# A change to a kernel

A Trainium2 kernel in raw Bass. Each change is traced through the code before it is run; then its result is given, and at the end why.

## The inputs

From the reference program:

~~~python
D_MODEL = 1024
BATCH = 1
SEQ = 1024
DEPTH = 1
DEC_BATCH = 8
DEC_SEQ = 1
PAST_LEN = 2048
PAGE_SIZE = 128
N_HEADS = 8
N_KV_HEADS = 2
GQA = N_HEADS // N_KV_HEADS
HEAD_DIM = 64
NSA_WIDTH = N_HEADS * HEAD_DIM
KV_WIDTH = 2 * N_KV_HEADS * HEAD_DIM
N_GATES = 3 * N_HEADS
CMP_LEN = 32
CMP_STRIDE = 16
CMP_RATIO = CMP_LEN // CMP_STRIDE
SEL_BLOCK = 64
N_SELECT = 16
WINDOW = 512
Q_BLOCK = 128
SSM_WIDTH = D_MODEL - NSA_WIDTH
SSM_GROUP = 16
SSM_GROUPS = SSM_WIDTH // SSM_GROUP
SSM_STATE = 64
MIX_WIDTH = NSA_WIDTH + SSM_WIDTH
IN_WIDTH = NSA_WIDTH + 3 * KV_WIDTH + N_GATES + SSM_WIDTH
D_FF = (D_MODEL * 11 // 4 + 127) // 128 * 128
CONV_W = 3
EPS = 1e-6
NEG = -1e30
BIG = 1e30
kernel_name = 'nsa_s5_hybrid_convffn_step'
~~~

The reference program's inputs, by name, type and shape:

~~~text
x_prompt: float32 [1, 1024, 1024]
x_sample: float32 [8, 1, 1024]
cache_kv_cmp: float32 [1, 160, 128, 2, 2, 64]
cache_kv_sel: float32 [1, 160, 128, 2, 2, 64]
cache_kv_win: float32 [1, 8, 512, 2, 2, 64]
state_ssm_re: float32 [1, 8, 32, 64]
state_ssm_im: float32 [1, 8, 32, 64]
state_ffn_conv: float32 [1, 8, 2, 5632]
page_table: int32 [8, 16]
norm_mix: float32 [1, 1024]
w_in: float32 [1, 1024, 1816]
pe_cmp: float32 [1, 2, 32, 64]
w_cmp: float32 [1, 2, 32, 64, 64]
ssm_a_re: float32 [1, 32, 64]
ssm_a_im: float32 [1, 32, 64]
ssm_log_dt: float32 [1, 32]
ssm_b_re: float32 [1, 32, 64, 16]
ssm_b_im: float32 [1, 32, 64, 16]
ssm_c_re: float32 [1, 32, 16, 64]
ssm_c_im: float32 [1, 32, 16, 64]
ssm_d: float32 [1, 512]
w_glu: float32 [1, 512, 1024]
b_glu: float32 [1, 1024]
w_out: float32 [1, 1024, 1024]
norm_ffn: float32 [1, 1024]
w_up: float32 [1, 1024, 5632]
conv_w: float32 [1, 3, 5632]
conv_b: float32 [1, 5632]
w_down: float32 [1, 2816, 1024]
norm_final: float32 [1024]
~~~

## The kernel

This version passes the check below. Parts that the changes do not touch are left out, as marked.

~~~python
import concourse.bass as bass
from concourse import mybir
F32 = mybir.dt.float32
F32R = mybir.dt.float32r
BF16 = mybir.dt.bfloat16
I32 = mybir.dt.int32
U32 = mybir.dt.uint32
ALU = mybir.AluOpType
ACT = mybir.ActivationFunctionType
AX = mybir.AxisListType
P = 128
D_MODEL = 1024
SEQ = 1024
# ... lines 14 to 18 left out
NH, NKV, HD = 8, 2, 64
GQA = NH // NKV
# ... lines 21 to 33 left out
WIN = 512
G, PS, GC = 32, 64, 16
# ... lines 36 to 39 left out
NF = DFF // P
SCALE = HD ** -0.5
# ... lines 42 to 50 left out
def plan(nc, k):
# ... lines 52 to 60 left out
    k.ones, o = at("ones", [P, P], F32, o)
# ... lines 62 to 79 left out
    k.qT, o = at("qT", [HD, NH, TOK], F32, o)
# ... lines 81 to 83 left out
def stage_load(nc, k):
# ... lines 85 to 96 left out
    with nc.Block() as block:
# ... lines 98 to 104 left out
        def _(pool):
            pool.memset(k.ident[:], 0.0).then_inc(const_made, 1)
            pool.memset(k.ones[:], 1.0)
# ... lines 108 to 121 left out
            pool.affine_select(out=k.seen_cmp[:], in_=k.ones[:, 0:64], compare_op=ALU.is_ge, fill=0.0,
                               base=-31, pattern=[[-SUB, 64]], channel_multiplier=1).then_inc(const_made, 1)
        @block.scalar
        def _(act):
            for n, v in enumerate((k.dram["norm_mix"][0], k.dram["norm_ffn"][0], k.dram["norm_final"], k.dram["b_glu"][0])):
# ... lines 127 to 130 left out
            for t in range(NT):
                act.wait_ge(xt_ready, 2 * t + 1)
                act.activation(k.xT[:, 0:4, t * P:t * P + P], k.ps[:, (2 * t) % 8, :].rearrange("p (a b) -> p a b", a=4),
                               ACT.Copy).then_inc(xt_act, 1)
            act.wait_ge(vt_ready, 1)
            act.activation(k.vcol[:], k.ps[:, 1, 0:32], ACT.Copy)
            act.activation(k.ccol[:], k.ps[:, 1, 32:32 + 8 * NF].rearrange("p (a b) -> p a b", a=4), ACT.Copy)
        @block.tensor
        def _(pe):
            pe.wait_ge(const_made, 3)
            for t in range(NT):
                if t % 4 == 0:
                    pe.wait_ge(x_loaded[t // 4], 16 if t == 0 else 32)
                for half in range(2):
                    if t >= 4:
                        pe.wait_ge(xt_act if half == 0 else xt_dve, t - 3)
                    for a in range(4):
                        mm = pe.transpose(k.ps[:, (2 * t + half) % 8, a * P:a * P + P],
                                          k.xtok[:, t, (4 * half + a) * P:(4 * half + a + 1) * P], k.ident[:])
# ... lines 150 to 169 left out
def stage_norm(nc, k, tag, dst, gain, tmp):
# ... lines 171 to 177 left out
    with nc.Block() as block:
# ... lines 179 to 187 left out
        def _(pe):
            for a in range(KD):
                pe.wait_ge(squared, a + 1)
                for c in range(3):
                    mm = pe.matmul(k.ps[:, c, 0:TG], k.ones[:], sq[:, a % 2, c * TG:c * TG + TG],
# ... lines 193 to 205 left out
def stage_project(nc, k):
# ... lines 207 to 220 left out
    k.stores.append(k.cmp_rows_stored)
# ... lines 222 to 225 left out
    with nc.Block() as block:
        @block.sync
        def _(sp):
# ... lines 229 to 236 left out
            for t in range(NT):
                sp.wait_ge(left_act, NQ + t + 1)
                sp.wait_ge(left_dve, NQ + t + 1)
                for n, out in enumerate(outs):
                    first = 0 if n < 2 else SEQ - WIN
                    if t * P >= first:
                        rows_to(out[0, 0, t * P - first:(t + 1) * P - first].rearrange("t a h d -> t (a h d)"),
# ... lines 244 to 246 left out
            for n, out in enumerate((k.dram["s_kv_cmp"], k.dram["s_kv_sel"], None)):
# ... lines 248 to 252 left out
        def _(pe):
            for j, (kind, t) in enumerate(JOBS):
# ... lines 255 to 258 left out
                if t == 0:
                    pe.wait_ge({"q": w_q, "kv": w_kv, "u": w_u}[kind], 16)
                for a in range(KD):
                    on = dict(start=(a == 0), stop=(a == KD - 1))
                    if kind == "q":
# ... lines 264 to 266 left out
                    elif kind == "kv":
# ... lines 268 to 277 left out
        def leave(eng, copy, half, left):
            for j, (kind, t) in enumerate(JOBS):
                bank = 4 * (j % 2)
                eng.wait_ge(projected, j + 1)
                if kind == "q":
                    ins = copy(k.qT[:, 2 * t + half].rearrange("p (c t) -> p c t", c=3),
                               k.ps[HD * half:HD * half + HD, bank:bank + 3, 0:TG])
                elif kind == "kv":
                    n = P if t < NT else NB
                    ins = copy(k.kv[0:n, t, half * KVH:(half + 1) * KVH], k.ps[0:n, bank + half, 0:KVH])
                else:
                    s = slice(half * SSMW // 2, (half + 1) * SSMW // 2)
                    src = k.ps[0:(P if t < CH else NB), bank + half, 0:256]
                    if t < CH:
                        ins = copy(k.U[:, half * G // 2:(half + 1) * G // 2, CH - 1 - t, :],
# ... lines 293 to 297 left out
        def _(act):
            leave(act, lambda o, i: act.activation(o, i, ACT.Copy), 0, left_act)
# ... lines 300 to 302 left out
    k.stores.append((rows_out, n_rows_out[0]))
# ... lines 304 to 310 left out
def stage_compress(nc, k):
# ... lines 312 to 338 left out
    with nc.Block() as block:
# ... lines 340 to 371 left out
        def _(pe):
            def turn(j, f, n):
# ... lines 374 to 388 left out
            for j in range(NB + 1):
# ... lines 390 to 394 left out
                for f in range(FILLS + 2):
                    F = FILLS * j + f
                    if f < FILLS:
# ... lines 398 to 400 left out
                        turn(j, f, n)
# ... lines 402 to 421 left out
        def _(act):
            def shift(j, n):
# ... lines 424 to 426 left out
                act.activation(k.late[:, j % 2, :, :, 0:n],
                               k.ps[HD:P, 4 + 2 * (j % 2):6 + 2 * (j % 2), 0:2 * P].rearrange("p h (x n) -> p h x n", x=2)[:, :, :, 0:n],
                               ACT.Copy).then_inc(shifted, 1)
            move(act, lambda o, i: act.activation(o, i, ACT.Copy), 0, moved_act, shift)
        @block.vector
        def _(dve):
# ... lines 433 to 440 left out
            def combine(j, n):
# ... lines 442 to 445 left out
                for c in range(4):
                    x, h = c // 2, c % 2
                    first = k.ps[0:HD, 4 + 2 * (j % 2) + h, x * P:x * P + n - 1]
                    last = k.late[:, j % 2, h, x, 1:n]
                    if j == 0:
                        for copy in range(2):
                            ins = dve.scalar_tensor_tensor(k.kcp[:, c, copy, 0:n - 1], first, k.cbias[:, x:x + 1], last,
                                                           ALU.add, ALU.add)
                    else:
                        ins = dve.scalar_tensor_tensor(k.kcs[HD * h:HD * h + HD, x, j - 1, 0:n - 1], first,
# ... lines 456 to 458 left out
def stage_prompt_compressed(nc, k):
# ... lines 460 to 467 left out
    scored = nc.alloc_semaphore("pc_scored")
# ... lines 469 to 477 left out
    with nc.Block() as block:
        @block.tensor
        def _(pe):
            for kvh in range(NKV):
                mm = pe.transpose(k.ps[:, 6, kvh * HD:kvh * HD + HD],
                                  k.kcp[:, NKV + kvh].rearrange("d c n -> d (c n)"), k.ident[0:HD, 0:HD])
            mm.then_inc(v_turned, 1)
            def scores(i):
# ... lines 486 to 488 left out
                for h in range(NH):
                    pe.matmul(k.ps[:, bank, h * 64:h * 64 + 64], k.identb[:], k.mask_cmp[:, i, :], start=True, stop=False)
                    mm = pe.matmul(k.ps[:, bank, h * 64:h * 64 + 64], k.qT[:, h, i * P:i * P + P],
                                   k.kcp[:, h // GQA, 0, :], start=False, stop=True)
                mm.then_inc(scored, 1)
            def values(i):
# ... lines 495 to 506 left out
                for h in range(NH):
                    half = slice(64 * (h % 2), 64 * (h % 2) + 64)
                    mm = pe.matmul(k.ps[:, 4 + 2 * (i % 2) + h % 2, h // 2 * HD:h // 2 * HD + HD], k.pcT[half, i % 2, h // 2, :],
                                   k.vcp[half, h // GQA, :], start=True, stop=True)
                mm.then_inc(valued, 1)
            scores(0)
            for i in range(NT):
                if i + 1 < NT:
                    scores(i + 1)
                values(i)
        @block.scalar
        def _(act):
            def keep(i):
                bank = 4 + 2 * (i % 2)
                act.activation(k.oacc[:, i].rearrange("p (a b d) -> p a b d", a=4, b=2),
                               k.ps[:, bank:bank + 2, 0:4 * HD].rearrange("p b (a d) -> p a b d", a=4),
                               ACT.Copy).then_inc(kept, 1)
            act.wait_ge(v_turned, 1)
            act.activation(k.vcp[:], k.ps[:, 6, 0:P].rearrange("p (h d) -> p h d", h=NKV), ACT.Copy).then_inc(v_turned, 1)
            act.activation(k.glog[:, 0:NT], k.kv[:, 0:NT, 3 * KVW:], ACT.Exp, scale=-1.0)
            act.activation(k.glog[0:NB, NT], k.kv[0:NB, NT, 3 * KVW:], ACT.Exp, scale=-1.0).then_inc(gated, 1)
            for i in range(NT):
                act.wait_ge(less_max, i + 1)
                if i >= 2:
                    act.wait_ge(turned, i - 1)
                act.activation(k.pc[:, i % 2], k.sc[:, i % 2], ACT.Exp, scale=SCALE).then_inc(powered, 1)
                if i >= 1:
                    act.wait_ge(valued, i)
                    keep(i - 1)
            act.wait_ge(valued, NT)
            keep(NT - 1)
        @block.vector
        def _(dve):
            link = Link(nc, dve, "pc_link")
            dve.wait_ge(gated, 1)
            link(dve.tensor_scalar(k.glog[:, 0:NT], k.glog[:, 0:NT], 1.0, None, ALU.add))
            link(dve.tensor_scalar(k.glog[0:NB, NT], k.glog[0:NB, NT], 1.0, None, ALU.add))
            dve.reciprocal(k.gates[:, 0:NT], k.glog[:, 0:NT])
            link(dve.reciprocal(k.gates[0:NB, NT], k.glog[0:NB, NT]))
            def less(i):
                dve.wait_ge(scored, i + 1)
                s = k.ps[:, i % 2, :].rearrange("p (h n) -> p h n", h=NH)
                link(dve.tensor_reduce(k.st[:, i, 0], s, AX.X, ALU.max))
                if i >= 2:
                    dve.wait_ge(powered, i - 1)
                dve.tensor_tensor(k.sc[:, i % 2], s, bc(k.st[:, i, 0], 2, 64), ALU.subtract).then_inc(less_max, 1)
            def weigh(i):
                dve.wait_ge(powered, i + 1)
                p = k.pc[:, i % 2]
                if i == 0:
                    link(dve.tensor_tensor(p, p, bc(k.seen_cmp[:], 1, NH), ALU.mult))
                link(dve.tensor_reduce(k.st[:, i, 1], p, AX.X, ALU.add))
                link(dve.tensor_scalar(k.st[:, i, 2], k.st[:, i, 1], 1e-30, None, ALU.max))
                link(dve.reciprocal(k.st[:, i, 3], k.st[:, i, 2]))
                link(dve.tensor_tensor(k.st[:, i, 1], k.st[:, i, 3], k.gates[:, i, 0::3], ALU.mult))
                dve.tensor_tensor(p, p, bc(k.st[:, i, 1], 2, 64), ALU.mult).then_inc(weighed, 1)
            def turn_out(i):
                dve.wait_ge(turned, i + 1)
                if i >= 2:
                    dve.wait_ge(valued, i - 1)
                dve.tensor_copy(k.pcT[:, i % 2], k.ps[:, 2 + i % 2, :].rearrange("p (a q) -> p a q", a=4)).then_inc(turned_out, 1)
            less(0)
            for i in range(NT):
                if i + 1 < NT:
                    less(i + 1)
                weigh(i)
                turn_out(i)
def stage_attend(nc, k):
    at = k.at
    k.kT, _ = at("kT", [P, 2, NKV, SEQ], F32R, k.off_mix)
    k.topT, _ = at("topT", [P, 2, 2 * GQA, P], F32R, k.off_q)
    k.q_up, o = at("q_up", [P, 2, GQA, P], F32R, k.off_att - 2112)
    k.q_rest, o = at("q_rest", [P, 2, GQA, P], F32R, o)
    k.v1, o = at("v1", [P, NT, 2, NKV, HD + 1], F32, o)
    k.prob_sel, o = at("prob_sel", [P, NT, GQA, P], F32, o)
    k.prob_win, o = at("prob_win", [P, WIN // P + 1, GQA, P], F32, o)
    k.k_up, _ = at("k_up", [P, 4, 4 * P], F32R, o - 8192)
    k.minus1, o = at("minus1", [P, P], F32R, o)
    k.top, o = at("top", [P, 2, 2, GQA], F32, o)
    k.norm, o = at("norm", [P, 2, 2, GQA], F32, o)
    k.part, o = at("part", [P, 2, GQA, HD], F32, o)
    probs = [k.prob_sel, k.prob_win]
    TOPT = slice(HD, HD + 2 * GQA)
    k_turned = nc.alloc_semaphore("k_turned")
    k_upper = nc.alloc_semaphore("k_upper")
# ... lines 592 to 598 stand in the diff
    powered = nc.alloc_semaphore("a_powered")
    valued = nc.alloc_semaphore("a_valued")
# ... lines 601 to 606 stand in the diff
        out = []
        for br, bl in enumerate(blocks_of(i)):
# ... lines 609 to 620 stand in the diff
                scores += 1
                while looks * n_scores < n_looks * scores:
                    ORDER.append(nxt[looks])
                    looks += 1
            if br == 0 and g:
                ORDER.append(("value", g - 1, 1))
        if g + 1 < len(GROUPS):
            ORDER.append(("turn", g + 1))
        ORDER.append(("value", g, 0))
    ORDER.append(("value", len(GROUPS) - 1, 1))
    SCORES = [step[1:] for step in ORDER if step[0] == "score"]
    VALUES = [step[1:] for step in ORDER if step[0] == "value"]
    LOOKS = [step for step in ORDER if step[0] in ("look", "turn")]
    looks_before = {step[1]: n for n, step in enumerate(LOOKS) if step[0] == "turn"}
    def scores_to(g, br):
        return max(n for n, s in enumerate(SCORES) if s[:2] == (g, br)) + 1
    def look_banks(n):
        return 2 * (n % 2)
    with nc.Block() as block:
        @block.tensor
        def _(pe):
            for c in range(4):
                src = KVW * (1 + c // 2)
                for a in range(4):
                    t = 4 * (c % 2) + a
                    mm = pe.transpose(k.ps[:, c, a * P:a * P + P], k.kv[:, t, src:src + P], k.ident[:])
                mm.then_inc(k_turned, 1)
            pe.wait_ge(k_split, 16)
            looks = scores = 0
            for kind, g, *rest in ORDER:
                i, kvh = GROUPS[g]
# ... lines 652 to 658 stand in the diff
                    masks = {i: k.mask_new, **({i - WIN // P: k.mask_old} if br else {})}
                    for h in range(nh):
                        col = h * 2 * 4 * P // nh
                        for b0, nb in runs(bl, masks):
                            for lo in range(b0, b0 + nb, 4):
                                n = min(4, b0 + nb - lo)
                                for p0, p1 in pieces(col + (lo - bl[0]) * P, n * P):
                                    out = k.ps[:, look_banks(looks) + p0 // 512, p0 % 512:p0 % 512 + p1 - p0]
                                    tok = (bl[0] * P) + p0 - col
                                    mm = pe.matmul(out, k.q_up[:, g % 2, h0 + h, :], k.kT[:, br, kvh, tok:tok + p1 - p0],
                                                   start=True, stop=b0 not in masks)
                                    if b0 in masks:
                                        mm = pe.matmul(out, k.identb[:], masks[b0][:], start=False, stop=True)
                    mm.then_inc(looked, 1)
                    looks += 1
                elif kind == "turn":
                    pe.wait_ge(reduced, looks)
                    pe.transpose(k.ps[0:2 * GQA, look_banks(looks), 0:P], k.top[:, g % 2].rearrange("p b h -> p (b h)"),
                                 k.ident[:]).then_inc(looked, 1)
                    looks += 1
                elif kind == "score":
                    br, b = rest
                    if scores >= 2:
                        pe.wait_ge(powered, scores - 1)
                    if br == 0 and b == 0:
                        pe.wait_ge(reduced, looks_before[g] + 1)
                    out = k.ps[:, 4 + scores % 2, :]
                    ks = k.kT[:, br, kvh, b * P:b * P + P]
                    mask = k.mask_old if b == i else k.mask_new if br and b == i - WIN // P else None
                    pe.matmul(out, ks, k.q_up[:, g % 2].rearrange("p h q -> p (h q)"), start=True, stop=False)
                    pe.matmul(out, ks, k.q_rest[:, g % 2].rearrange("p h q -> p (h q)"), start=False, stop=False)
                    if mask is not None:
                        pe.matmul(out, k.identb[:], bc(mask[:], 1, GQA), start=False, stop=False)
# ... lines 692 to 698 stand in the diff
                    if g:
                        pe.wait_ge(weighed, VALUES.index((g - 1, br)) + 1)
                    for h in range(GQA):
                        for b in bl:
                            mm = pe.matmul(k.ps[:, 6 + br, h * (HD + 1):(h + 1) * (HD + 1)], probs[br][:, b - bl[0], h, :],
                                           k.v1[:, b, br, kvh, :], start=(b == bl[0]), stop=(b == i))
                    mm.then_inc(valued, 1)
        @block.scalar
        def _(act):
            for c in range(4):
                act.wait_ge(k_turned, c + 1)
                act.activation(k.k_up[:, c], k.ps[:, c, :], ACT.Copy).then_inc(k_upper, 1)
                act.wait_ge(k_upper, c + 1)
# ... lines 712 to 720 stand in the diff
                act.activation(probs[br][:, b - first].rearrange("p h q -> p (h q)"), k.ps[:, 4 + n % 2, :], ACT.Exp,
# ... lines 722 to 739 stand in the diff
                dve.wait_ge(k_upper, c + 1)
                for kvh in range(NKV):
                    rows = slice(HD * kvh, HD * (kvh + 1))
                    dve.tensor_tensor(k.kT[HD:P, c // 2, kvh, 4 * P * (c % 2):4 * P * (c % 2 + 1)], k.ps[rows, c, :],
                                      k.k_up[rows, c].bitcast(F32), ALU.subtract).then_inc(k_split, 1)
            for br in range(2):
                v = KVW * (1 + br) + P
                dve.tensor_copy(k.v1[:, :, br, :, 0:HD], k.kv[:, 0:NT, v:v + P].rearrange("p t (h d) -> p t h d", h=NKV))
            dve.memset(k.topT[HD:P].bitcast(F32), 0.0)
            dve.memset(k.v1[:].rearrange("p t b h d -> p (t b h) d")[:, :, HD:HD + 1], 1.0).then_inc(v_set, 1)
            dve.wait_ge(v_set, 1)
# ... lines 751 to 757 stand in the diff
                    s = k.ps[:, look_banks(looks):look_banks(looks) + 2, :].rearrange("p a n -> p (a n)")
                    dve.tensor_reduce(k.top[:, g % 2, br, h0:h0 + nh], s.rearrange("p (h n) -> p h n", h=nh)[:, :, 0:w], AX.X, ALU.max
                                      ).then_inc(reduced, 1)
                    looks += 1
                elif kind == "turn":
                    dve.wait_ge(looked, looks + 1)
                    if g >= 2:
                        dve.wait_ge(scored, scores_to(g - 2, 1))
                    dve.tensor_tensor(k.topT[TOPT, g % 2], bc(k.ps[0:2 * GQA, look_banks(looks), 0:P], 1, 2 * GQA),
                                      bc(k.ident[0:2 * GQA, 0:2 * GQA], 2, P), ALU.mult).then_inc(reduced, 1)
                    looks += 1
                elif kind == "value":
                    br, = rest
                    dve.wait_ge(valued, values + 1)
                    o = k.ps[:, 6 + br, 0:GQA * (HD + 1)].rearrange("p (h d) -> p h d", h=GQA)
                    steps = 4 * values
                    dve.reciprocal(k.norm[:, br, 0], o[:, :, HD]).then_inc(added, 1)
                    dve.wait_ge(added, steps + 1)
                    gate = k.gates[:, i, 3 * GQA * kvh:3 * GQA * (kvh + 1)].rearrange("p (h z) -> p h z", z=3)[:, :, 1 + br]
                    dve.tensor_tensor(k.norm[:, br, 1], k.norm[:, br, 0], gate, ALU.mult).then_inc(added, 1)
                    dve.wait_ge(added, steps + 2)
                    dve.tensor_tensor(k.part[:, br], o[:, :, 0:HD], bc(k.norm[:, br, 1], 2, HD), ALU.mult).then_inc(weighed, 1)
                    dve.wait_ge(weighed, values + 1)
                    acc = k.oacc[:, i, GQA * HD * kvh:GQA * HD * (kvh + 1)].rearrange("p (h d) -> p h d", h=GQA)
                    dve.tensor_tensor(acc, k.part[:, br], acc, ALU.add).then_inc(added, 2)
                    dve.wait_ge(added, steps + 4)
                    values += 1
def runs(blocks, masks):
    out = []
    for b in blocks:
        if b not in masks and out and out[-1][0] not in masks:
            out[-1] = (out[-1][0], out[-1][1] + 1)
        else:
            out.append((b, 1))
    return out
def pieces(start, size):
    out, end = [], start + size
    while start < end:
        stop = min(end, (start // 512 + 1) * 512)
        out.append((start, stop))
        start = stop
    return out
def stage_turn_attention(nc, k):
    turned = nc.alloc_semaphore("t_turned")
    kept_act = nc.alloc_semaphore("t_kept_act")
    kept_dve = nc.alloc_semaphore("t_kept_dve")
    with nc.Block() as block:
        @block.tensor
        def _(pe):
            for i in range(NT):
                for a in range(4):
                    mm = pe.transpose(k.ps[:, i, a * P:a * P + P], k.oacc[:, i, a * P:a * P + P], k.ident[:])
                mm.then_inc(turned, 1)
        @block.scalar
        def _(act):
            for i in range(0, NT, 2):
                act.wait_ge(turned, i + 1)
                act.activation(k.mixT[:, 0:4, i * P:i * P + P], k.ps[:, i, :].rearrange("p (a q) -> p a q", a=4), ACT.Copy)
        @block.vector
        def _(dve):
            for i in range(1, NT, 2):
                dve.wait_ge(turned, i + 1)
                dve.tensor_copy(k.mixT[:, 0:4, i * P:i * P + P], k.ps[:, i, :].rearrange("p (a q) -> p a q", a=4))
class Steps:
    def __init__(self, nc, name, steps):
        self.sem, self.steps, self.base = nc.alloc_semaphore(name), steps, 0
    def mark(self, ins, step):
        ins.then_inc(self.sem, 1)
    def wait(self, eng, step):
        eng.wait_ge(self.sem, self.base + self.steps.index(step) + 1)
    def again(self):
        self.base += len(self.steps)
NH2 = NB // 2
R = NH2 * NH
SLOTS = SUB + WIN // P
def stage_sample_prepare(nc, k):
    at = k.at
    o = k.off_q + 33024 + NT * KVG * 4
    k.off_s1 = k.off_q + 0
    o = (k.off_att + 31) // 32 * 32
# ... lines 838 to 847 left out
    with nc.Block() as block:
# ... lines 849 to 876 left out
        def _(dve):
            dve.memset(k.qsm[:], 0.0).then_inc(zeroed, 1)
            dve.wait_ge(zeroed, 1)
            for kvh in range(NKV):
                hs = slice(kvh * GQA, (kvh + 1) * GQA)
                dve.tensor_copy(k.qsm[HD * kvh:HD * kvh + HD, :, hs], k.qT[:, hs, SEQ:TOK].rearrange("d h b -> d b h"))
            dve.wait_ge(kn_turned, 1)
            dve.tensor_copy(k.knT[:].rearrange("p a b -> p (a b)"), k.ps[:, 0, 0:2 * NB])
def stage_sample_attention(nc, k):
# ... lines 886 to 911 left out
    scored = nc.alloc_semaphore("s_scored")
# ... lines 913 to 921 left out
    with nc.Block() as block:
# ... lines 923 to 950 left out
        def _(pe):
            for n in range(2):
# ... lines 953 to 964 left out
                def score(F):
# ... lines 966 to 973 left out
                    mm.then_inc(scored, 1)
# ... lines 975 to 1033 left out
        def _(act):
            for n in range(2):
                for F in range(n * NH2 * FILLS, (n + 1) * NH2 * FILLS, 2):
                    act.wait_ge(turned, F + 1)
                    if F >= 4:
                        act.wait_ge(scored, F - 3)
                    act.activation(k.keyT[:, F % 4], k.ps[:, F % 4, :].rearrange("p (a q) -> p a q", a=4), ACT.Copy
                                   ).then_inc(moved_act, 1)
                vector.wait(act, "cmp max")
                scalar.mark(act.activation(k.pcs[:, 0, 0:NCMP], k.ps[0:R, 6, 0:NCMP], ACT.Exp, bias=k.ss[:, 0, 1:2], scale=SCALE,
                                           accum_out=k.ss[:, 0, 2:3]), "cmp exp")
                vector.wait(act, "sel max")
                scalar.mark(act.activation(k.sbuf[:, 0:PAST + 1], k.sbuf[:, 0:PAST + 1], ACT.Exp, bias=k.ss[:, 1, 1:2],
                                           scale=SCALE, accum_out=k.ss[:, 1, 2:3]), "sel exp")
                vector.wait(act, "win max")
                scalar.mark(act.activation(k.wbuf[:, 0:WIN + 1], k.wbuf[:, 0:WIN + 1], ACT.Exp, bias=k.ss[:, 2, 1:2],
                                           scale=SCALE, accum_out=k.ss[:, 2, 2:3]), "win exp")
# ... lines 1051 to 1055 left out
        def _(dve):
# ... lines 1057 to 1061 left out
            for n in range(2):
                def take(b):
                    dve.wait_ge(scored, FILLS * (b + 1))
                    dve.tensor_copy(k.sT[:, :, b % NH2 * NH:(b % NH2 + 1) * NH],
                                    k.ps[:, 4 + b % 2, 0:SLOTS * NH].rearrange("p (s h) -> p s h", h=NH)).then_inc(taken, 1)
                for F in range(n * NH2 * FILLS + (n * NH2 * FILLS + 1) % 2, (n + 1) * NH2 * FILLS, 2):
                    dve.wait_ge(turned, F + 1)
                    if F >= 4:
                        dve.wait_ge(scored, F - 3)
# ... lines 1071 to 1091 left out
                link(dve.tensor_reduce(k.scT[0:NCMP, 0:R // GQA], k.pcsT[0:NCMP, 0, :].rearrange("p (a g) -> p a g", g=GQA),
                                       AX.X, ALU.add))
                vector.mark(dve.tensor_copy(k.pcsT[0:NCMP, 2, :].rearrange("p (a g) -> p a g", g=GQA),
                                            bc(k.scT[0:NCMP, 0:R // GQA], 2, GQA)), "heads summed")
# ... lines 1096 to 1108 left out
                link(dve.tensor_scalar(k.imp[:, 3, 0:NSEL], k.imp[:, 3, 0:NSEL], 1.0, -NEG, ALU.subtract, ALU.mult))
# ... lines 1110 to 1118 left out
                for br, (buf, last, name) in enumerate(((k.sbuf, PAST, "sel"), (k.wbuf, WIN, "win"))):
# ... lines 1120 to 1129 left out
                for h in range(NH):
                    src = k.ps[HD * (h // GQA):HD * (h // GQA) + HD, 7, 64:64 + R].rearrange("d (b h) -> d b h", h=NH)[:, :, h]
# ... lines 1132 to 1137 left out
def cmul(link, dve, out, a, b, tmp, conj=False):
    link(dve.tensor_tensor(tmp[0], a[0], b[0], ALU.mult))
    link(dve.tensor_tensor(tmp[1], a[1], b[1], ALU.mult))
    link(dve.tensor_tensor(out[0], tmp[0], tmp[1], ALU.add if conj else ALU.subtract))
    link(dve.tensor_tensor(tmp[0], a[0], b[1], ALU.mult))
    link(dve.tensor_tensor(tmp[1], a[1], b[0], ALU.mult))
    link(dve.tensor_tensor(out[1], tmp[0], tmp[1], ALU.subtract if conj else ALU.add))
# ... lines 1145 to 1171 left out
def stage_ssm_parameters(nc, k):
# ... lines 1173 to 1193 left out
    with nc.Block() as block:
        @block.sync
        def _(sp):
# ... lines 1197 to 1199 left out
            for n, c in enumerate((k.dram["ssm_c_re"], k.dram["ssm_c_im"])):
                sp.dma_start(k.Cin[:, n], c[0].rearrange("g c p -> c g p")).then_inc(b_in, 16)
            for n, b in enumerate((k.dram["ssm_b_re"], k.dram["ssm_b_im"])):
                for g2 in range(2):
                    sp.dma_start(k.Bin[PS * g2:PS * g2 + PS, n], b[0, g2::2].rearrange("j p c -> p j c")).then_inc(b_in, 16)
            for n, h in enumerate((k.dram["state_ssm_re"], k.dram["state_ssm_im"])):
# ... lines 1206 to 1212 left out
        def _(act):
# ... lines 1214 to 1219 left out
            act.activation(k.PA[:, T1], k.PA[:, T2], ACT.Sin, scale=0.5).then_inc(sined, 1)
            act.wait_ge(formed, H_T)
            act.activation(k.h0[:].rearrange("p a b -> p (a b)"), k.ps[:, 7, 0:2 * P], ACT.Copy).then_inc(h_kept, 1)
            act.wait_ge(formed, B_T)
            for n in range(2):
                act.activation(k.BT[:, n].rearrange("p (x a) q -> p x (a q)", x=4), k.ps[:, 4 * n:4 * n + 4, :], ACT.Copy
                               ).then_inc(b_kept, 1)
            act.wait_ge(formed, KK_T)
            for g2 in range(2):
                act.activation(k.KK[:].rearrange("c (x a g) q -> c g x a q", x=4, g=2)[:, g2],
                               k.ps[0:GC, g2::2, :].rearrange("c x (a q) -> c x a q", a=4), ACT.Copy).then_inc(kk_kept, 1)
        @block.tensor
        def _(pe):
            pe.wait_ge(params, 1)
            for n, q in enumerate(SHORT):
# ... lines 1235 to 1255 left out
            for j in range(NJ):
                for g2 in range(2):
                    half = slice(PS * g2, PS * g2 + PS)
                    for n in range(2):
                        mm = pe.matmul(k.ps[0:GC, 2 * (j // 4) + g2, j % 4 * P:j % 4 * P + P], k.Bb[half, n, j],
                                       k.CW[half, n, j, 0:CH].rearrange("p s c -> p (s c)"), start=(n == 0), stop=(n == 1))
            mm.then_inc(formed, 1)
        @block.vector
        def _(dve):
# ... lines 1265 to 1284 left out
            link(dve.tensor_scalar(t(T0), t(T0), MAGIC, None, ALU.subtract))
# ... lines 1286 to 1298 left out
            link(dve.tensor_scalar(t(ZR), t(ABR), 1.0, None, ALU.subtract))
# ... lines 1300 to 1305 left out
            tt(T2, T0, T1, ALU.subtract)
# ... lines 1307 to 1324 left out
            for m in range(3):
                nxt = [k.ph[:, m % 2, n] for n in range(2)]
                cmul(link, dve, nxt, cur, cur, [B(7), B(8)])
                cur = nxt
# ... lines 1329 to 1349 left out
def stage_ssm_states(nc, k):
# ... lines 1351 to 1364 left out
    k.stores.append((ssm_out, 64))
    with nc.Block() as block:
# ... lines 1367 to 1404 left out
        def _(act):
            for x in range(8):
                act.wait_ge(uc_turned, x + 1)
                act.activation(k.uc[:, 4 * x:4 * x + 4, :].rearrange("p g n -> p (g n)"), k.ps[:, x, :], ACT.Copy).then_inc(uc_kept, 1)
            act.wait_ge(us_turned, 1)
            act.activation(k.usT[:].rearrange("c g b -> c (g b)"), k.ps[0:GC, 0, 0:G * NB], ACT.Copy).then_inc(us_kept, 1)
            act.wait_ge(ends_turned, 1)
            act.activation(k.ends[0:NJ, 1], k.ps[0:NJ, 1, 0:2 * P].rearrange("p (n q) -> p n q", n=2), ACT.Copy).then_inc(ends_kept, 1)
            act.wait_ge(ends_kept, 1)
            for n, out in enumerate((k.dram["p_ssm_re"], k.dram["p_ssm_im"])):
                act.dma_start(out[0, 0].rearrange("(j g) p -> j (g p)", g=2), k.ends[0:NJ, 1, n]).then_inc(ssm_out, 16)
            act.activation(k.ends[:, 2], k.ps[:, 2, 0:2 * P].rearrange("p (n q) -> p n q", n=2), ACT.Copy).then_inc(ends_kept, 1)
            act.wait_ge(ends_kept, 2)
            for n, out in enumerate((k.dram["s_ssm_re"], k.dram["s_ssm_im"])):
# ... lines 1419 to 1421 left out
        def _(dve):
# ... lines 1423 to 1428 left out
            for m in range(7):
# ... lines 1430 to 1432 left out
                nxt = [k.ph[:, (m + 1) % 2, n] for n in range(2)]
                cmul(link, dve, nxt, cur, cur, [k.PB[:, 7], k.PB[:, 8]])
                cur = nxt
# ... lines 1436 to 1447 left out
            link(dve.tensor_tensor(H[0], k.decay[:], H[0], ALU.subtract))
# ... lines 1449 to 1463 left out
def stage_ssm_outputs(nc, k):
# ... lines 1465 to 1479 left out
    with nc.Block() as block:
# ... lines 1481 to 1484 left out
        def _(pe):
            for x in range(4):
                for g2 in range(2):
                    for a in range(4):
                        j = 4 * x + a
                        half = slice(PS * g2, PS * g2 + PS)
                        out = k.ps[:, 2 * x + g2, a * P:a * P + P]
                        pe.matmul(out, k.uc[:, 2 * j + g2, :], k.TZ[:, 2 * j + g2, :], start=True, stop=False)
                        for n in range(2):
                            mm = pe.matmul(out, k.H[half, n, j, 0:NCH], k.CW[half, n, j, 1:].rearrange("p s c -> p (s c)"),
# ... lines 1495 to 1497 left out
            for g2 in range(2):
                for j in range(NJ):
                    half = slice(PS * g2, PS * g2 + PS)
                    out = k.ps[0:NB, g2, j * GC:j * GC + GC]
                    pe.matmul(out, k.usT[:, 2 * j + g2, :], k.K0[:, 2 * j + g2, :], start=True, stop=False)
                    for n in range(2):
                        mm = pe.matmul(out, k.h0[half, n, j::NJ], k.CW[half, n, j, 1], start=False, stop=(n == 1))
# ... lines 1505 to 1527 left out
        def _(act):
# ... lines 1529 to 1540 left out
            for t in range(0, CH, 2):
                act.wait_ge(g_turned, t + 1)
                act.activation(k.gT[:, :, t:SEQ:CH], k.ps[:, t, :].rearrange("p (a n) -> p a n", a=4), ACT.Copy).then_inc(g_act, 1)
# ... lines 1544 to 1603 left out
def stage_ffn_up(nc, k):
# ... lines 1605 to 1609 left out
    left = [nc.alloc_semaphore(f"u_left{n}") for n in range(2)]
# ... lines 1611 to 1616 left out
    k.stores.append((hist_out, 16))
    w_up = k.dram["w_up"][0].rearrange("(a p) (z f c) -> p a z f c", p=P, z=2, c=P)
    with nc.Block() as block:
# ... lines 1620 to 1648 left out
        def _(act):
# ... lines 1650 to 1652 left out
            for z in range(2):
                act.activation(k.histT[:, z * NF:(z + 1) * NF].rearrange("p f b r -> p (f b r)"), k.ps[:, 3 + 4 * z, 0:22 * 16], ACT.Copy
# ... lines 1655 to 1657 left out
            with act.Fori(0, NF // 2) as i:
                for u in range(2):
                    act.wait_ge(gated, i * 2 + (u + 1))
                    act.wait_ge(noted, i * 4 + (2 * u + 2))
                    for z in range(2):
                        act.wait_ge(product[z], i * 2 + (u + 1 + 2 * z))
                        src = k.ps[:, 4 * z:4 * z + 3, 0:TG]
                        act.activation(k.hu[:, z, 2:].rearrange("p (c t) -> p c t", c=3), src, ACT.Copy)
                        act.activation(k.cv[:, z].rearrange("p (c t) -> p c t", c=3), src, ACT.Identity,
                                       bias=k.ccol[:, 3, bass.ds(i * 2 + (u + z * NF), 1)],
                                       scale=k.ccol[:, 2, bass.ds(i * 2 + (u + z * NF), 1)]).then_inc(left[z], 1)
# ... lines 1669 to 1703 left out
def stage_ffn_down(nc, k):
# ... lines 1705 to 1711 left out
    k.stores.append((out, 32))
    NL = 2 * NF // 4
    with nc.Block() as block:
# ... lines 1715 to 1741 left out
        def _(act):
            for n in range(NL):
                act.wait_ge(turned, n + 1)
                act.activation(k.last_row[:, 4 * P * n:4 * P * (n + 1)], k.ps[0:NB + 2, 3 + 4 * (n % 2), :], ACT.Copy).then_inc(kept, 1)
# ... lines 1746 to 1756 left out
def stage_results(nc, k):
# ... lines 1758 to 1764 left out
    k.stores.append((out, 16 * (NT + 1)))
    with nc.Block() as block:
        @block.tensor
        def _(pe):
            for t in range(NT):
                for half in range(2):
                    if t >= 4:
                        pe.wait_ge(kept_dve if half else kept_act, t - 3)
                    for a in range(4):
                        mm = pe.transpose(k.ps[:, (2 * t + half) % 8, a * P:a * P + P], k.mixT[:, 4 * half + a, t * P:t * P + P], k.ident[:])
                    mm.then_inc(turned, 1)
            for half in range(2):
                pe.wait_ge(kept_dve if half else kept_act, 5)
                for a in range(4):
                    mm = pe.transpose(k.ps[0:NB, half, a * P:a * P + P], k.mixT[:, 4 * half + a, SEQ:TOK], k.ident[:])
                mm.then_inc(turned, 1)
        @block.scalar
        def _(act):
            for t in range(NT):
                act.wait_ge(turned, 2 * t + 1)
                act.activation(k.y_row[:, t, 0:512], k.ps[:, 2 * t % 8, :], ACT.Copy).then_inc(kept_act, 1)
            act.wait_ge(turned, 2 * NT + 1)
            act.activation(k.ys_row[:, 0:512], k.ps[0:NB, 0, :], ACT.Copy).then_inc(kept_act, 1)
# ... lines 1788 to 1803 left out
def build(nc, k, upto=99):
# ... lines 1805 to 1825 left out
    for n, s in enumerate(steps):
# ... lines 1827 to 1842 left out
def kernel(**inputs):
# ... lines 1844 to 1851 left out
    for name in INPUTS:
        a = _np.ascontiguousarray(inputs[name])
        arrays[f"in_{name}"] = a
        k.dram[name] = nc.dram_tensor(f"in_{name}", a.shape, _mybir.dt.from_np(a.dtype), kind="ExternalInput").ap()
    for name, shape in OUTPUTS.items():
        k.dram[name] = nc.dram_tensor(f"out_{name}", shape, _mybir.dt.float32, kind="ExternalOutput").ap()
# ... lines 1858 to 1860 left out
~~~

## The check

Each version is built for the chip and then run in the instruction-level simulator with its race detector on. The run must end, and the outputs must be finite and agree with the reference within bounds. A version can fail by a data race, a semaphore race, a deadlock, NaN or inf, wrong values, a read of memory that it has not written, or a refusal by the build. The simulator fills memory that was never written with NaN and refuses most reads of bytes that still belong to an earlier tile.

## Change 1, to the kernel above

~~~diff
--- before.py
+++ after.py
@@ -592,7 +592,7 @@
     k_split = nc.alloc_semaphore("k_split")
     v_set = nc.alloc_semaphore("v_set")
     staged = nc.alloc_semaphore("q_staged")
-    q_link = nc.alloc_semaphore("q_link")
+    q_upper = nc.alloc_semaphore("q_upper")
     looked = nc.alloc_semaphore("a_looked")
     reduced = nc.alloc_semaphore("a_reduced")
     scored = nc.alloc_semaphore("a_scored")
@@ -601,6 +601,9 @@
     weighed = nc.alloc_semaphore("a_weighed")
     added = nc.alloc_semaphore("a_added")
     GROUPS = [(i, kvh) for i in range(NT) for kvh in range(NKV)]
+    def q_of(g):
+        i, kvh = GROUPS[g]
+        return k.qT[:, GQA * kvh:GQA * (kvh + 1), i * P:i * P + P]
     def blocks_of(i):
         return [list(range(i + 1)), list(range(max(0, i - WIN // P), i + 1))]
     def looks_of(i):
@@ -609,12 +612,14 @@
             n = 1 if len(bl) > 4 else 2 if len(bl) > 2 else 4
             out += [(br, h, n) for h in range(0, GQA, n)]
         return out
-    ORDER = [("look", 0, *s) for s in looks_of(0)] + [("turn", 0)]
+    ORDER = [("split", 0)] + [("look", 0, *s) for s in looks_of(0)] + [("turn", 0)]
     for g, (i, kvh) in enumerate(GROUPS):
         nxt = [("look", g + 1, *s) for s in looks_of(GROUPS[g + 1][0])] if g + 1 < len(GROUPS) else []
         both = blocks_of(i)
         n_scores, n_looks = len(both[0]) + len(both[1]), len(nxt)
         scores = looks = 0
+        if nxt:
+            ORDER.append(("split", g + 1))
         for br in range(2):
             for b in both[br]:
                 ORDER.append(("score", g, br, b))
@@ -652,7 +657,7 @@
                 if kind == "look":
                     br, h0, nh = rest
                     if h0 == 0 and br == 0:
-                        pe.wait_ge(staged, g + 1)
+                        pe.wait_ge(staged, 2 * g + 2)
                     if looks >= 2:
                         pe.wait_ge(reduced, looks - 1)
                     bl = blocks_of(i)[br]
@@ -692,7 +697,7 @@
                     pe.matmul(out, k.minus1[HD:P, :], k.topT[HD:P, g % 2, GQA * br:GQA * (br + 1), :].rearrange("r h q -> r (h q)"),
                               start=False, stop=True).then_inc(scored, 1)
                     scores += 1
-                else:
+                elif kind == "value":
                     br, = rest
                     bl = blocks_of(i)[br]
                     pe.wait_ge(powered, scores_to(g, br))
@@ -712,9 +717,18 @@
                 for kvh in range(NKV):
                     act.activation(k.kT[0:HD, c // 2, kvh, 4 * P * (c % 2):4 * P * (c % 2 + 1)], k.k_up[HD * kvh:HD * (kvh + 1), c],
                                    ACT.Copy).then_inc(k_split, 1)
+            def upper(g):
+                if g >= 2:
+                    act.wait_ge(scored, scores_to(g - 2, 1))
+                for half in range(2):
+                    act.activation(k.q_up[HD * half:HD * half + HD, g % 2], q_of(g), ACT.Copy).then_inc(q_upper, 1)
+            act.activation(k.minus1[:], k.ones[:], ACT.Copy, scale=-1.0)
+            upper(0)
             act.wait_ge(k_split, 16)
             for n, (g, br, b) in enumerate(SCORES):
                 first = blocks_of(GROUPS[g][0])[br][0]
+                if br == 0 and b == first and g + 1 < len(GROUPS):
+                    upper(g + 1)
                 act.wait_ge(scored, n + 1)
                 if b == first and g:
                     act.wait_ge(valued, VALUES.index((g - 1, br)) + 1)
@@ -722,18 +736,11 @@
                                scale=SCALE).then_inc(powered, 1)
         @block.gpsimd
         def _(pool):
-            pool.tensor_scalar(k.minus1[:], k.ones[:], -1.0, None, ALU.mult)
-            for g, (i, kvh) in enumerate(GROUPS):
-                q = k.qT[:, GQA * kvh:GQA * (kvh + 1), i * P:i * P + P]
+            for g in range(len(GROUPS)):
+                pool.wait_ge(q_upper, 2 * g + 2)
                 if g >= 2:
                     pool.wait_ge(scored, scores_to(g - 2, 1))
-                pool.tensor_copy(k.q_up[0:HD, g % 2], q).then_inc(q_link, 1)
-                pool.wait_ge(q_link, 2 * g + 1)
-                up = k.q_up[0:HD, g % 2].bitcast(F32)
-                pool.tensor_copy(k.q_up[HD:P, g % 2], up)
-                pool.tensor_tensor(k.q_rest[0:HD, g % 2], q, up, ALU.subtract).then_inc(q_link, 1)
-                pool.wait_ge(q_link, 2 * g + 2)
-                pool.tensor_copy(k.q_rest[HD:P, g % 2], k.q_rest[0:HD, g % 2].bitcast(F32)).then_inc(staged, 1)
+                pool.tensor_tensor(k.q_rest[HD:P, g % 2], q_of(g), k.q_up[0:HD, g % 2].bitcast(F32), ALU.subtract).then_inc(staged, 1)
         @block.vector
         def _(dve):
             for c in range(4):
@@ -751,7 +758,11 @@
             looks = values = 0
             for kind, g, *rest in ORDER:
                 i, kvh = GROUPS[g]
-                if kind == "look":
+                if kind == "split":
+                    dve.wait_ge(q_upper, 2 * g + 2)
+                    dve.tensor_tensor(k.q_rest[0:HD, g % 2], q_of(g), k.q_up[0:HD, g % 2].bitcast(F32), ALU.subtract
+                                      ).then_inc(staged, 1)
+                elif kind == "look":
                     br, h0, nh = rest
                     w = len(blocks_of(i)[br]) * P
                     dve.wait_ge(looked, looks + 1)
~~~

### Trace

1. Hunks in order.
 - Semaphore `q_link` becomes `q_upper`.
 - `q_of(g)` returns the qT slice, [64, 4, 128].
 - ORDER gains `("split", 0)` first and `("split", g + 1)` at the head of each group that has a successor.
 - The PE look wait becomes `staged >= 2 * g + 2`.
 - The PE `else` becomes `elif kind == "value"`.
 - ScalarE now writes `minus1` and both halves of `q_up`, two `q_upper` increments per group.
 - GpSimd writes only `q_rest[HD:P]` and increments `staged`.
 - VectorE writes `q_rest[0:HD]` at "split" and increments `staged`.

2. Does the new ORDER entry disturb the counting helpers? SCORES, VALUES and LOOKS filter by kind, so "split" enters none of them. On PE a "split" matches no branch now that the last one is `elif kind == "value"`. VectorE has its own branch for it, and "value" was already tested by name there. The counts stand.

3. Are the operands legal? The ScalarE copies read partitions 0-63 and write 0-63 or 64-127 in SBUF, into F32R, as a rounding copy. VectorE's `tensor_tensor` has two SBUF inputs, qT and `q_up[0:HD]`, both starting at partition 0, so the different-quadrant hazard does not arise. GpSimd touches SBUF only. Its inputs start at 0 and its output at 64, and both its inputs come from ScalarE behind `pool.wait_ge(q_upper, 2 * g + 2)`. No tile grows.

4. Is `minus1` written before PE uses it? ScalarE issues it before `upper(0)`, whose copies increment `q_upper`. The Trainium skill describes ScalarE's queue as strict FIFO. GpSimd waits for `q_upper >= 2`, then increments `staged`, on which PE waits. First use is in score 0, later still. The chain holds if completions on ScalarE follow queue order.

5. Overwriting of `q_up[g % 2]`. `upper(2)` waits `scored >= scores_to(0, 1)`, so PE is done with group 0. Had the two subtractions of group 0 read `q_up` by then? VectorE's split 0 precedes its looks 0, and PE's first score waits `reduced >= looks_before[0] + 1`, so split 0 is behind it. GpSimd's part depends on `staged`, examined next. Writes to `q_rest[g % 2]` by VectorE have no direct `scored` wait, but `q_upper >= 2g + 2` follows ScalarE's own `scored` wait for group g-2.

6. Which increments can meet `pe.wait_ge(staged, 2)` for g = 0? There are two producers: GpSimd, one per group, and VectorE, one per split. The intended pair is GpSimd 0 and VectorE 0. GpSimd 1 needs `q_upper >= 4`, with no `scored` wait because g = 1 is below 2. `q_upper` reaches 4 in `upper(1)`, issued at n = 0 before `act.wait_ge(scored, 1)`; `upper(1)` has no `scored` wait either. Its only gate is `act.wait_ge(k_split, 16)`.

7. Does `k_split` order VectorE's split 0 ahead of this? ScalarE supplies 4 * 2 = 8 and VectorE 8. VectorE's eighth comes in the c loop. After it VectorE still issues two v1 copies, a memset of topT, the ones memset, `dve.wait_ge(v_set, 1)`, and only then split 0. So ScalarE can pass 16, run `upper(1)`, and GpSimd can issue its second increment while VectorE is still filling v1. `staged` then reads 2 from GpSimd 0 and GpSimd 1, with VectorE 0 absent. Equally GpSimd 0 and VectorE 0 may supply the 2. Nothing orders GpSimd 1 with PE's wait.

8. Does that mix reach wrong data? The look for group 0 reads only `q_up` and kT. Both `q_up` halves precede GpSimd 0. Score 0 reads `q_rest`: VectorE's half is ordered by `reduced`. For GpSimd's half, VectorE can contribute at most one increment before look 0 passes, since split 1 stands after turn 0, which needs `looked`. So a count of 2 contains GpSimd 0. Values would be right; the semaphore itself is ambiguous.

9. Middle trip, g = 5: PE waits `staged >= 12`. GpSimd 6 needs `q_upper >= 14`, so `upper(6)`, which waits `scored >= scores_to(4, 1)`. During group 4 the first look of group 5 is appended after the first score, because `0 * n_scores < n_looks * 1`, and a second score exists, so PE has passed the wait of look 5 before group 4's last score. GpSimd 6 is therefore ordered after the wait. VectorE's split 6 stands after turn 5. Here the 12 increments are exactly six and six. The last, g = 15, expects 32 with 16 from each and nothing further. The ambiguity is confined to g = 0.

10. Deadlock? `upper(g + 1)` waits for scores of g-1, all already waited for by ScalarE in its own loop. VectorE's split g+1 waits `q_upper >= 2g + 4`, reached once ScalarE has exponentiated group g-1. Those steps need PE scores and values of g-2, all earlier in ORDER on both PE and VectorE. For g = 0 `upper(1)` needs only `k_split`. No cycle appears.

11. Weighing. Memory accesses appear ordered and the arithmetic is the same rounding split. The fault met first is PE's first wait on `staged`, which GpSimd's second increment can meet in place of VectorE's first. The printed code elsewhere mostly keeps one semaphore per producing engine, `kept_act` and `kept_dve` for example, and shared `k_split` is awaited only at its full total. A detector that checks semaphore ordering should report this one. The forecast is a semaphore race; the residual chance of passing lies in a detector that looks only at memory or at a favourable schedule.

Verdict before the run: it fails with a semaphore race (chance of passing: 24 in 100).

### Result

The version failed with a semaphore race.

~~~text
SemaphoreRace: PE (I-3070) waits for semaphore $149 q_staged >= 2, which can be met by Pool (I-5198) (incremented it to 1), Pool (I-5200) (incremented it to 2) and also by Pool (I-5198) (incremented it to 1), DVE (I-5263) (incremented it to 3): on hardware the wait may pass after either.
~~~

## Trying a fix

Steps 6 and 7 found it: I-5198 and I-5200 are GpSimd's groups 0 and 1, I-5263 VectorE's split 0, and I-3070 PE's wait for 2 on `q_staged`. One producer must remain; VectorE's half is already ordered by `reduced`. Shared `k_split` needs its full total.

~~~diff
--- before.py
+++ after.py
@@ -658,5 +658,5 @@
                     br, h0, nh = rest
                     if h0 == 0 and br == 0:
-                        pe.wait_ge(staged, 2 * g + 2)
+                        pe.wait_ge(staged, g + 1)
                     if looks >= 2:
                         pe.wait_ge(reduced, looks - 1)
@@ -761,6 +761,5 @@
                 if kind == "split":
                     dve.wait_ge(q_upper, 2 * g + 2)
-                    dve.tensor_tensor(k.q_rest[0:HD, g % 2], q_of(g), k.q_up[0:HD, g % 2].bitcast(F32), ALU.subtract
-                                      ).then_inc(staged, 1)
+                    dve.tensor_tensor(k.q_rest[0:HD, g % 2], q_of(g), k.q_up[0:HD, g % 2].bitcast(F32), ALU.subtract)
                 elif kind == "look":
                     br, h0, nh = rest
~~~

With GpSimd alone on `staged`, its later increments follow the counted ones in queue order. VectorE's split g precedes its turn g, whose `reduced` increment every group's first score awaits; `scored` then carries that order back to ScalarE's reuse of `q_up`. No semaphore is added. The risk is that a detector wants a direct increment on the split, but `v1` copies already rely on a later increment. Passing is likely. Chance of passing: 88 in 100.

The patched version passed the check.

The run confirms that the patch, which changes two statements, passes; it was not run on a chip. It cures the fault: PE's count now belongs to GpSimd alone. What goes is PE's direct wait for VectorE's half before the looks, which do not read `q_rest`; the split of the work stays. "One producer must remain" is too strong: what is needed is that unordered sets of increments cannot meet one wait.

## Why change 1 failed

The message gives the rule: a wait must not be reachable by different sets of increments that nothing orders. An increment that the wait did not count is harmless if it is ordered after the wait or after the counted ones; here GpSimd's second is ordered after neither. Before the change GpSimd alone incremented `staged`, once per group, and PE waited for `g + 1`, so its later increments always followed the counted ones.

By the code, the early pass would not corrupt data on a chip, as step 8 concludes. This chip reading was not run.

The trace in hindsight. The forecast was right, and by the real cause; steps 6 and 7 decided it.

Step 3 is false where it says "both its inputs come from ScalarE". Of the two inputs, only `q_up` is written by the copies that increment `q_upper`. qT comes from the earlier project block, where the printed ScalarE call `leave(act, ..., 0, left_act)` writes only heads `2 * t + 0`; the writer of the other half is left out. The conclusion on legality is unaffected. Step 8 is too narrow where it says that the look for group 0 reads only `q_up` and kT: block 0 is in `masks`, so that look also reads `k.identb` and `k.mask_new`. The change touches neither, so step 8's conclusion stands.

Step 5's order through `reduced` holds, and the patched version rests on it. Recounted and correct: 8 + 8 `k_split` increments; 12 and 14 for g = 5; 32 for g = 15. The first result settles step 11's doubt whether the detector reports an ambiguity that leaves the data right.

To carry over. When a change lets two engines increment one semaphore that a third awaits by total, check for each wait, the first trips above all, whether a later increment of one producer, ordered neither after the wait nor after the increments that the wait counts, can fill the other's share. Where buffer-reuse waits start only at `g >= 2`, they do not hold the second trip's increment behind the first trip's wait, so another order is needed there.
